# A change to a kernel

A Trainium2 kernel in Tile. Each change is traced through the code before it is run; then its result is given, and at the end why.

## The inputs

From the reference program:

~~~python
D_MODEL = 1024
BATCH = 1
SEQ = 512
DEPTH = 1
D_MIX = D_MODEL
D_A = D_MIX // 2
D_B = D_MIX - D_A
N_HEADS_A = 8
HEAD_DIM_A = D_A // N_HEADS_A
N_GROUPS_B = 8
GROUP_DIM_B = D_B // N_GROUPS_B
CHUNK = 128
CONV_WIDTH = 31
D_IN = 2 * D_A + 2 * D_B
D_FF = -(-8 * D_MODEL // (3 * 256)) * 256
N_MOD = 6
EPS = 1e-6
DEPTH_2 = 2
HEAD_DIM = 64
FOX_HEADS = 8
NSA_HEADS = 8
NSA_KV_GROUPS = 2
NSA_GROUP_SIZE = NSA_HEADS // NSA_KV_GROUPS
CMP_BLOCK = 32
CMP_STRIDE = 16
SLC_BLOCK = 64
N_SELECT = 16
WINDOW = 512
Q_BLOCK = 128
POOL_WINDOWS = (2, 4, 8, 16)
POOL_GROUP = D_MODEL // len(POOL_WINDOWS)
FFN_HIDDEN = -(-8 * D_MODEL // (3 * 256)) * 256
RMS_EPS = 1e-6
NEG_INF = -1e30
BIG = 1e30
N_EVEN = (DEPTH_2 + 1) // 2
N_ODD = DEPTH_2 // 2
MIX_WIDTH = (FOX_HEADS + NSA_HEADS) * HEAD_DIM
KV_DIM = NSA_KV_GROUPS * HEAD_DIM
IN_COLS = sum(IN_SIZES)
_drawn_inputs = setup_inputs
def setup_inputs(seed=0):
    out = dict(first_inputs(seed))
    for name, value in second_inputs(seed + 1).items():
        if name != "x":
            out[name + "_2"] = value
    return out
def setup_inputs(seed=0):
    import zlib
    import numpy as np
    out = dict(_drawn_inputs(seed))
    spreads = {}
    factors = {'b_in': 4.644, 'a_ln_g': 4.483, 'a_ln_b': 8.0, 'b_conv_b': 4.27, 'b_gn_b': 6.684}
    for name, (base, spread) in spreads.items():
        noise = np.random.default_rng([zlib.crc32(name.encode()), seed]).standard_normal(out[name].shape)
        drawn = base * np.exp(spread * noise) if base else spread * noise
        out[name] = __import__('jax').numpy.asarray(drawn.astype(out[name].dtype))
    for name, factor in factors.items():
        out[name] = (out[name] * factor).astype(out[name].dtype)
    return out
~~~

## The kernel

This version passes the check below. Parts that the changes do not touch are left out, as marked.

~~~python
from collections import deque
from contextlib import ExitStack
import concourse.bass as bass
import concourse.tile as tile
from concourse import mybir
from concourse._compat import with_exitstack
F32 = mybir.dt.float32
F32R = mybir.dt.float32r
AF = mybir.ActivationFunctionType
OP = mybir.AluOpType
AX = mybir.AxisListType
PSUM = bass.MemoryType.PSUM
P = 128
S = 512
D = 1024
KD = 8
# ... lines 17 to 19 left out
HS = 256
EPS = 1e-6
HALVES = ((0, 256), (256, 512))
FULL = ((0, 512),)
NB = 41
@with_exitstack
def body(ctx: ExitStack, tc: tile.TileContext, I: dict, out, dbg=None):
    nc = tc.nc
    cp = ctx.enter_context(tc.tile_pool(name="cp", bufs=1))
    ar = ctx.enter_context(tc.tile_pool(name="ar", bufs=NB))
    tp = ctx.enter_context(tc.tile_pool(name="tp", bufs=1))
    ps = ctx.enter_context(tc.tile_pool(name="ps", bufs=1, space=PSUM))
    V, G, SC, TE = nc.vector, nc.gpsimd, nc.scalar, nc.tensor
    def A(name, dt=F32):
        return ar.tile([P, 2, S], dt, tag="m", name=name)
    def T(name="t"):
        return tp.tile([P, S], F32, tag="t", name=name, bufs=4)
    def SQ():
        return tp.tile([P, S], F32, tag="sq", name="sq", bufs=3)
    def ACC():
        return tp.tile([P, S], F32, tag="acc", name="acc", bufs=3)
    def small(w, name):
        return tp.tile([P, w], F32, tag=f"sm{w}", name=name, bufs=6)
    def MM():
        return ps.tile([P, S], F32, tag="mm", name="mm", bufs=4)
    def ST():
        return ps.tile([P, S], F32, tag="st", name="st", bufs=2)
    def AXP():
        return ps.tile([P, S], F32, tag="ax", name="ax", bufs=2)
    def act(o, i, f=AF.Identity, **kw):
        return SC.activation(o, i, f, **kw)
    def stt(o, a, s, b, op0, op1):
        return V.scalar_tensor_tensor(o, a, s, b, op0=op0, op1=op1)
    def tt(o, a, b, op):
        return V.tensor_tensor(o, a, b, op=op)
    def ts(o, a, s, op, s2=None, op2=None):
        if op2 is None:
            return V.tensor_scalar(o, a, s, None, op0=op)
        return V.tensor_scalar(o, a, s, s2, op0=op, op1=op2)
    def dump(name, tiles):
        if dbg is not None and name in dbg:
            for k, t in enumerate(tiles):
                nc.sync.dma_start(dbg[name][:, k, :], t)
    ident = cp.tile([P, P], F32, name="ident")
    ones = cp.tile([P, P], F32, name="ones")
    epsc = cp.tile([P, 1], F32, name="epsc")
    V.memset(ones, 1.0)
    V.memset(epsc, EPS)
    G.affine_select(ident, ones, pattern=[[-1, P]], compare_op=OP.is_equal, fill=0.0, base=0, channel_multiplier=1)
    vecs = {}
    def flat(apx):
# ... lines 71 to 112 stand in the diff
        for ch in range(2):
            for b in range(2):
                for j in range(4):
                    TE.matmul(pq[32 * j:32 * j + 32, ch * HS:(ch + 1) * HS], lhsT=c32[:, 4 * b + j, :], rhs=sl[2 * ch + b][:, j, :],
                              start=(b == 0), stop=(b == 1))
        sb = T("adasb")
# ... lines 119 to 137 stand in the diff
            def v(t):
                return fl(t).rearrange("p (k m) -> p k m", k=kt)
            raw = A("raw")
# ... lines 141 to 154 stand in the diff
            self.ahead(self.look)
            return r
        def take_(self):
# ... lines 158 to 163 stand in the diff
        W.plan([(0, P, 0, n, rows_of(w, k0, kt, c0, n))], kt, n)
    w_in = I["w_in"][0]
    for c in range(4):
        plan_cols(w_in, 0, 8, 1024 + c * P, P)
        plan_cols(w_in, 0, 8, 1536 + c * P, P)
    for g in range(2):
        for b in range(2):
            plan_cols(w_in, 4 * b, 4, 512 + g * HS, HS)
    for c in range(4):
# ... lines 173 to 185 stand in the diff
            plan_cols(up, 0, 8, m * P, P)
        def dn(m, k0, kts):
            for kt in kts:
                plan_cols(down, k0, kt, m * P, P)
                k0 += kt
        for m in range(KF0 + 1):
            gu(m)
        for m in range(KD - 1):
            dn(m, 0, (7, 7))
        for m in range(KF0 + 1, KF):
            gu(m)
        dn(KD - 1, 0, (7, 7))
        for m in range(KD):
            dn(m, KF0, (8,))
    plan_ffn(I["w_ffn_in"][0][:, :FF], I["w_ffn_in"][0][:, FF:], I["w_ffn_out"][0])
    awi = I["attn_w_in_2"][0]
    FQ, FK, FV, FFG, NQ, KC, VC, KS, VS, KW, VW, NG = 0, 512, 1024, 1536, 1544, 2056, 2184, 2312, 2440, 2568, 2696, 2824
    plan_cols(awi, 0, 8, KC, P)
    plan_cols(awi, 0, 8, VC, P)
    plan_cols(awi, 0, 8, KS, P)
    plan_cols(awi, 0, 8, KW, P)
    for k0, kt in ((0, 3), (3, 3), (6, 2)):
        W.plan([(0, P, 0, 128, rows_of(awi, k0, kt, VS, 128)), (0, P, 128, 256, rows_of(awi, k0, kt, VW, 128)),
                (0, P, 256, 264, rows_of(awi, k0, kt, FFG, 8)), (0, P, 264, 288, rows_of(awi, k0, kt, NG, 24))], kt, 288)
    for p in range(4):
        W.plan([(0, P, 0, 64, rows_of(awi, 0, 8, NQ + 64 * p, 64)), (0, P, 64, 128, rows_of(awi, 0, 8, NQ + 256 + 64 * p, 64))], 8, P)
    for p in range(4):
        plan_cols(awi, 0, 8, FQ + P * p, P)
        plan_cols(awi, 0, 8, FK + P * p, P)
    for g in range(2):
        for b in range(2):
            plan_cols(awi, 4 * b, 4, FV + g * HS, HS)
    awo = I["attn_w_out_2"][0]
    for m in range(8):
        cs = slice(m * P, (m + 1) * P)
        prt = [(0, P, 0, P, awo[0:512, cs].rearrange("(k p) m -> p k m", p=P), 4, 8)]
        for g in range(2):
            prt.append((64 * g, 64 * g + 64, 0, P, awo[512 + 256 * g:768 + 256 * g, cs].rearrange("(k p) m -> p k m", p=64), 0, 4))
        W.plan(prt, 8, P)
    plan_ffn(I["ffn_w_gate_2"][0], I["ffn_w_up_2"][0], I["ffn_w_down_2"][0])
    for g in range(4):
        W.plan([(0, P, 0, 256, I["pool_w_2"][0, g].rearrange("(k p) m -> p k m", p=P))], 2, 256)
    plan_ffn(I["ffn_w_gate_2"][1], I["ffn_w_up_2"][1], I["ffn_w_down_2"][1])
    def wk(slabs):
        for wh, wl, kt in slabs:
            for k in range(kt):
                yield wh[:, k], wl[:, k]
    class Opd:
        def __init__(self, n, name, lazy=False):
            self.t = [None if lazy else A(name, F32R) for _ in range(n)]
        def mm3(self, o, k, wh, wl, c0, c1, start, stop):
            hh, hl = self.t[k][:, 0, c0:c1], self.t[k][:, 1, c0:c1]
            TE.matmul(o, lhsT=wh, rhs=hh, start=start, stop=False)
            TE.matmul(o, lhsT=wh, rhs=hl, start=False, stop=False)
            TE.matmul(o, lhsT=wl, rhs=hh, start=False, stop=stop)
        def put(self, k, t, c0, c1, shift=None, scale=None):
            hh, hl = self.t[k][:, 0, c0:c1], self.t[k][:, 1, c0:c1]
            if scale is not None:
                act(hh, t, AF.Copy, scale=scale)
                stt(hl, t, scale, hh.bitcast(F32), OP.mult, OP.subtract)
            elif shift is not None:
                act(hh, t, AF.Identity, bias=shift)
                stt(hl, t, shift, hh.bitcast(F32), OP.add, OP.subtract)
            else:
                act(hh, t, AF.Copy)
                tt(hl, t, hh.bitcast(F32), OP.subtract)
        def tok(self, k, i):
            return self.t[k][:, 0, i * P:(i + 1) * P], self.t[k][:, 1, i * P:(i + 1) * P]
    def mm_tile(o, op, slabs, c0, c1, k0=0):
        lst = list(wk(slabs))
        for k, (wh, wl) in enumerate(lst):
            op.mm3(o, k0 + k, wh, wl, c0, c1, k == 0, k == len(lst) - 1)
    def mm_tok(o, op, slabs, i):
        lst = list(wk(slabs))
        for k, (wh, wl) in enumerate(lst):
            th, tl = op.tok(k, i)
            TE.matmul(o, lhsT=th, rhs=wh, start=(k == 0), stop=False)
            TE.matmul(o, lhsT=tl, rhs=wh, start=False, stop=False)
            TE.matmul(o, lhsT=th, rhs=wl, start=False, stop=(k == len(lst) - 1))
    def rstd(acc, c0, c1, d):
        nt = (c1 - c0) // P
        pst = ST()
        for i in range(nt):
            TE.matmul(pst[:, i:i + 1], lhsT=acc[:, c0 + i * P:c0 + (i + 1) * P], rhs=ones[:, 0:1], start=True, stop=True)
        sd = small(4, "sd")
        act(sd[:, :nt], pst[:, :nt], AF.Sqrt, scale=1.0 / d, bias=epsc)
        rs = small(4, "rs")
# ... lines 273 to 287 stand in the diff
        else:
            q = SQ()
            act(q[:, c0:c1], src, AF.Square, **kw)
            tt(acc[:, c0:c1], acc[:, c0:c1], q[:, c0:c1], OP.add)
    def normed(hx, acc, c0, c1, g, shift):
        psb = stats(acc, c0, c1, D)
        for k in range(KD):
# ... lines 295 to 300 stand in the diff
        for i in range(4):
# ... lines 302 to 387 stand in the diff
            pst = ST()
            for i in range(nt):
                TE.matmul(pst[:, 2 * i:2 * i + 2], lhsT=q[:, i * P:(i + 1) * P],
                          rhs=blk.rearrange("p (e x) -> p e x", e=2)[:, :, 0], start=True, stop=True)
            sd = small(8, "sd8")
# ... lines 393 to 426 stand in the diff
    for g in range(2):
        sl = [W.take(), W.take()]
        for i in range(4):
            pv = MM()
            mm_tok(pv[:, :HS], hx, sl, i)
            t = T("vb")
# ... lines 433 to 441 stand in the diff
    vss = cp.tile([P, 4], F32, name="vss")
    for i in range(4):
        act(vt[i], vt[i], AF.Identity, bias=nmu[:, i:i + 1])
        q = SQ()
        act(q, vt[i], AF.Square, accum_out=vss[:, i:i + 1])
    act(vss, vss, AF.Sqrt, scale=1.0 / 512, bias=epsc)
    vrs = cp.tile([P, 4], F32, name="vrs")
    V.reciprocal(vrs, vss)
    uu = [A("uT"), A("uT")]
    uT = [uu[c // 2][:, c % 2] for c in range(4)]
    for c in range(4):
        sl = [W.take()]
# ... lines 454 to 509 stand in the diff
        left = {h: n_of for h in HALVES}
        for m, c0, c1 in seq:
            step(m, c0, c1)
            for h in HALVES:
                if c0 <= h[0] and h[1] <= c1:
                    left[h] -= 1
                    if left[h] == 0:
                        if h == HALVES[1]:
                            W.ahead(6)
                        close(*h)
    def lazy(per):
        cache = {}
        def get(m):
            if m not in cache:
                cache[m] = [W.take() for _ in range(per)]
            return cache[m]
        return get
    def gate_up_step(op, hid, get):
        def f(m, c0, c1):
            n = c1 - c0
            sl = get(m)
            if hid.t[m] is None:
                hid.t[m] = A("hid", F32R)
            pg, pu = MM(), MM()
            mm_tile(pg[:, :n], op, sl[:1], c0, c1)
            mm_tile(pu[:, :n], op, sl[1:], c0, c1)
            t = T("silu")
            act(t[:, :n], pg[:, :n], AF.Silu)
            p = T("prod")
# ... lines 539 to 545 stand in the diff
        for u in halved(range(3)):
# ... lines 547 to 552 stand in the diff
            dn0(m, o)
        for m in range(KD - 1):
            down0(m)
        for m in range(KF0 + 1, KF):
            gu(m, 0, S)
        down0(KD - 1)
        if mid is not None:
            mid()
        get2 = lazy(1)
        def down1(m, c0, c1):
            o = MM()
# ... lines 564 to 577 stand in the diff
            self.g, self.nxt = g, nxt
            self.accm = ACC()
            self.accx = None if last else ACC()
        def m(self, k, c0, c1):
            return self.mg[k // 2][:, k % 2, c0:c1]
        def close(self, c0, c1):
            psb = stats(self.accm, c0, c1, D)
            for k in range(0, KD, 2):
                t = T()
                for kk in range(k, k + 2):
                    stt(t[:, (kk - k) * HS:(kk - k + 1) * HS], self.m(kk, c0, c1), self.g[:, kk:kk + 1], psb, OP.mult, OP.mult)
                tt(X[:, k:k + 2, c0:c1], X[:, k:k + 2, c0:c1], t.rearrange("p (k t) -> p k t", k=2), OP.add)
                if self.accx is not None:
                    for kk in range(k, k + 2):
                        acc_sq(self.accx, kk == 0, X[:, kk, c0:c1], c0, c1)
            self.nxt(self.accx, c0, c1)
    def post_ffn(op, g, nxt, last=False, mid=None):
        st = {}
        def dn0(m, o):
            if "p" not in st:
                st["p"] = Post(g, nxt, last)
            act(st["p"].m(m, 0, S), o, AF.Copy)
        def dn1(m, o, c0, c1):
            p = st["p"]
            mv = p.m(m, c0, c1)
            tt(mv, mv, o, OP.add)
            acc_sq(p.accm, m == 0, mv, c0, c1)
        ffn(op, dn0, dn1, lambda c0, c1: st["p"].close(c0, c1), mid)
    def post_proj(mm, g, scale, nxt, one=False):
        p = Post(g, nxt)
        def step(m, c0, c1):
            o = MM()
            ov = o[:, :c1 - c0]
            mm(ov, m, c0, c1)
            if scale is None:
                act(p.m(m, c0, c1), ov, AF.Copy)
            else:
                act(p.m(m, c0, c1), ov, AF.Copy, scale=scale[:, m:m + 1])
            acc_sq(p.accm, m == 0, p.m(m, c0, c1), c0, c1)
        run(halved(range(KD)) if one else halved(range(4)) + halved(range(4, KD)), KD, step, p.close)
    nx = {}
    def to_norm(g, shift=None):
        nx["h"] = None
        def f(accx, c0, c1):
            if c0 == 0:
                nx["h"] = Opd(KD, "h")
            normed(nx["h"], accx, c0, c1, g, shift)
        return f
    accx = ACC()
    geto = lazy(1)
    def wout_step(m, c0, c1):
        o = MM()
        ov = o[:, :c1 - c0]
        mm_tile(ov, hy, geto(m), c0, c1)
# ... lines 632 to 644 stand in the diff
            stt(t[:, :n], X[:, k, c0:c1], gf[:, k:k + 1], psb, OP.mult, OP.mult)
# ... lines 646 to 652 stand in the diff
    ks, kw = kvt[:, 0], kvt[:, 1]
    t2 = A("t2")
    get4 = lazy(1)
    def evac_kv(m, o, c0, c1):
        if m >= 2:
            V.tensor_copy(kvt[:, m - 2, c0:c1], o)
            return
        rv = t2[:, m].rearrange("p (g t) -> p g t", g=2)
        ov = o.rearrange("p (t r) -> p r t", r=2)
        for g in range(2):
            for q in range(2):
                V.tensor_copy(rv[64 * q:64 * q + 64, g, c0 // 2:c1 // 2], ov[64 * g:64 * g + 64, q, :])
    for m, c0, c1 in halved(range(4)):
        o = MM()
        mm_tile(o[:, :HS], hu, get4(m), c0, c1)
        evac_kv(m, o[:, :HS], c0, c1)
    vsw = A("vsw")
    ffz = cp.tile([P, 4, 8], F32, name="ffz")
    gat = cp.tile([P, 4, 24], F32, name="gat")
    sl = [W.take() for _ in range(3)]
    for i in range(4):
        o = MM()
        mm_tok(o[:, :288], hu, sl, i)
        V.tensor_copy(vsw[:, i // 2, (i % 2) * HS:(i % 2 + 1) * HS], o[:, :HS])
        V.tensor_copy(ffz[:, i, :], o[:, 256:264])
        act(gat[:, i, :], o[:, 264:288], AF.Sigmoid)
    def pair_proj(dst, scale=None):
        o = MM()
        mm_tile(o, hu, [W.take()], 0, S)
        if scale is None:
            V.tensor_copy(dst, o)
        else:
            act(dst, o, AF.Copy, scale=scale)
    nqt = [A("nq"), A("nq")]
    nq = [nqt[p // 2][:, p % 2] for p in range(4)]
    for p in range(4):
        pair_proj(nq[p], -0.125)
    bfb = cp.tile([P, 8], F32, name="bfb")
    nc.scalar.dma_start(bfb, I["fox_b_f_2"].to_broadcast([P, 8]))
    lf = cp.tile([P, 4, 8], F32, name="lf")
    e1 = cp.tile([P, 4, 8], F32, name="e1")
    e2 = cp.tile([P, 4, 8], F32, name="e2")
    e3 = cp.tile([P, 4, 8], F32, name="e3")
    tt(ffz, ffz, bfb.unsqueeze(1).to_broadcast([P, 4, 8]), OP.add)
    ts(e1, ffz, 0.0, OP.min)
    ts(e2, ffz, 0.0, OP.max)
    tt(e2, e1, e2, OP.subtract)
    act(e2, e2, AF.Exp)
    ts(e3, e2, 1.0, OP.add)
    act(lf, e3, AF.Ln)
    tt(lf, e1, lf, OP.subtract)
    stt(e1, e3, 1.0, e2, OP.subtract, OP.subtract)
    V.reciprocal(e3, e3)
    tt(e1, e1, e3, OP.mult)
    tt(lf, lf, e1, OP.add)
    misc = A("misc")
    ut, crow = misc[:, 0], misc[:8, 1]
    G.memset(ut, 1.0)
    G.affine_select(ut[:, :P], ut[:, :P], pattern=[[1, P]], compare_op=OP.is_ge, fill=0.0, base=0, channel_multiplier=-1)
    pc = AXP()
    for j in range(4):
        TE.matmul(pc[:8, j * P:], lhsT=lf[:, j, :], rhs=ut[:, :S - j * P], start=(j == 0), stop=(j == 3))
    V.tensor_copy(crow, pc[:8, :])
    pt = AXP()
    for i in range(4):
        TE.transpose(pt[:, 8 * i:8 * i + 8], crow[:, i * P:(i + 1) * P], ident[:8, :8])
    nct = cp.tile([P, 4, 8], F32, name="nct")
    ts(nct.rearrange("p i h -> p (i h)"), pt[:, :32], -1.0, OP.mult)
    oneh = A("oneh")[:8].rearrange("p a (h x) -> p (a h) x", h=4)
# ... lines 722 to 724 left out
    G.iota(dist, pattern=[[-1, S]], base=384, channel_multiplier=1, allow_small_or_imprecise_dtypes=True)
    G.affine_select(dist, dist, pattern=[[-1, S]], compare_op=OP.is_ge, fill=1e33, base=384, channel_multiplier=1)
# ... lines 727 to 760 left out
    G.iota(dcm, pattern=[[P, 4], [-16, 32]], base=-31, channel_multiplier=1, allow_small_or_imprecise_dtypes=True)
    G.affine_select(dcm, dcm, pattern=[[P, 4], [-16, 32]], compare_op=OP.is_ge, fill=1e33, base=-31, channel_multiplier=1)
# ... lines 763 to 774 left out
        V.tensor_reduce(mn, lv, axis=AX.X, op=OP.min)
# ... lines 776 to 779 left out
        V.tensor_reduce(sm, lv, axis=AX.X, op=OP.add)
# ... lines 781 to 791 left out
    def parts(big_, sm_):
        f = big_.rearrange("p a c -> p (a c)")
        return [f[:, 0:512], f[:, 512:1024], sm_]
    def scores(u):
        q, k, r0, bias, gate = u
# ... lines 797 to 804 left out
        pv = [None] * 4
# ... lines 806 to 854 left out
        later.append(lambda p=p: pair_proj(fq[p], -0.125))
        later.append(lambda p=p: pair_proj(fk[p]))
# ... lines 857 to 868 left out
    for p in range(4):
        st = {}
# ... lines 871 to 895 left out
    for gi, (k, cmpb, p, br) in enumerate(groups):
# ... lines 897 to 900 left out
    def pv_pair(n):
        gi, bi, e, u, vf = units_[n]
        k, cmpb, p, br = groups[gi]
        first = bi == 0
# ... lines 905 to 938 left out
        G.iota(icnt, pattern=[[0, 4], [1, 16]], base=1, channel_multiplier=0, allow_small_or_imprecise_dtypes=True)
# ... lines 940 to 945 left out
        G.affine_select(bm, bm, pattern=[[0, 4], [1, HS]], compare_op=OP.is_ge, fill=0.0, base=0, channel_multiplier=-1)
# ... lines 947 to 956 left out
    def to_pool(accx, c0, c1):
        rs = rstd(accx, c0, c1, D)
# ... lines 959 to 984 left out
    def pool_mm(o, m, c0, c1):
        g, e = divmod(m, 2)
        wh, wl, _ = getp(g)[0]
        for kk in range(2):
            cs = slice(e * P, (e + 1) * P)
# ... lines 990 to 1021 left out
~~~

## The check

Each version is built for the chip and then run in the instruction-level simulator with its race detector on. The run must end, and the outputs must be finite and agree with the reference within bounds. A version can fail by a data race, a semaphore race, a deadlock, NaN or inf, wrong values, a read of memory that it has not written, or a refusal by the build. The simulator fills memory that was never written with NaN and refuses most reads of bytes that still belong to an earlier tile. Tile gives a tile its slot at its first write; tiles of one tag take their slots in the order in which the code first writes them, while other ready work may be reordered; a deadlock over slots is found when the kernel is built.

## Change 1, to the kernel above

~~~diff
--- before.py
+++ after.py
@@ -71,42 +71,43 @@
         n = len(apx.shape)
         letters = "abcde"[:n]
         return apx.rearrange(f"{' '.join(letters)} -> ({' '.join(letters)})") if n > 1 else apx
+    sel = cp.tile([P, 1], F32, name="sel")
+    V.tensor_reduce(sel, ident.rearrange("p (j r) -> p j r", j=4)[:, :, 0:1], axis=AX.XY, op=OP.add)
     def load_vecs(gi, grp):
         rt = T("rowt")
         r0 = 0
         for name, src, n in grp:
-            nc.scalar.dma_start(rt[r0:r0 + n, :P], flat(src).rearrange("(r p) -> r p", p=P))
+            nc.sync.dma_start(rt[r0:r0 + n, :P], flat(src).rearrange("(r p) -> r p", p=P))
             r0 += n
-        pt = AXP()
-        TE.transpose(pt[:, :r0], rt[:r0, :P], ident[:r0, :r0])
-        col = cp.tile([P, r0], F32, name=f"col{gi}")
-        V.tensor_copy(col, pt[:, :r0])
-        c0 = 0
-        for name, src, n in grp:
-            vecs[name] = col[:, c0:c0 + n]
-            c0 += n
-    load_vecs(0, [("c", I["c"], 8)])
+        def turn():
+            pt = ST()
+            TE.transpose(pt[:, :r0], rt[:r0, :P], ident[:r0, :r0])
+            col = cp.tile([P, r0], F32, name=f"col{gi}")
+            V.tensor_copy(col, pt[:, :r0])
+            c0 = 0
+            for name, src, n in grp:
+                vecs[name] = col[:, c0:c0 + n]
+                c0 += n
+        return turn
+    turn_c = load_vecs(0, [("c", I["c"], 8)])
     xt = []
     for i in range(4):
         a = A("xtok")
-        nc.scalar.dma_start(a, I["x"][0, i * P:(i + 1) * P, :].rearrange("p (j c) -> p j c", j=2))
+        nc.sync.dma_start(a, I["x"][0, i * P:(i + 1) * P, :].rearrange("p (j c) -> p j c", j=2))
         xt.append(a)
+    turn_1 = load_vecs(1, [("norm1", I["norm1_g"], 8), ("adab", I["ada_b"], 48), ("b_in", I["b_in"], 16)])
     ada = I["ada_w"][0]
-    def ada_load(w, c0, eng):
+    def ada_load(w, c0):
         sl = []
         for ch in range(2):
             for b in range(2):
                 a = A("adaw").rearrange("p a c -> p (a c)").rearrange("p (k m) -> p k m", k=4)
                 cs = slice(c0 + ch * HS, c0 + (ch + 1) * HS)
-                eng.dma_start(a, w[b * S:(b + 1) * S, cs].rearrange("(k p) m -> p k m", p=P))
+                nc.sync.dma_start(a, w[b * S:(b + 1) * S, cs].rearrange("(k p) m -> p k m", p=P))
                 sl.append(a)
         return sl
-    ada0 = [ada_load(ada, S * p, nc.sync) for p in range(4)]
-    load_vecs(1, [("norm1", I["norm1_g"], 8), ("adab", I["ada_b"], 48), ("b_in", I["b_in"], 16)])
     cact = cp.tile([P, KD], F32, name="cact")
-    act(cact, vecs["c"], AF.Silu)
     c32 = cp.tile([P, KD, 32], F32, name="c32")
-    V.tensor_copy(c32, cact.unsqueeze(2).to_broadcast([P, KD, 32]))
     mod = cp.tile([P, 64], F32, name="mod")
     def ada_pair(sl, col, bias):
         pq = MM()
@@ -119,19 +120,18 @@
         act(sb, pq, AF.Copy)
         pt = ST()
         for j in range(4):
-            TE.transpose(pt[:, j * P:(j + 1) * P], sb[:, j * P:(j + 1) * P], ident)
-        rd = small(4, "rd")
-        V.tensor_reduce(rd, pt.rearrange("p (j q r) -> p j q r", j=4, q=4)[:, :, :, 0], axis=AX.X, op=OP.add)
-        tt(mod[:, col:col + 4], rd, bias, OP.add)
+            TE.matmul(pt[:, j:j + 1], lhsT=sb[:, j * P:(j + 1) * P], rhs=sel, start=True, stop=True)
+        tt(mod[:, col:col + 4], pt[:, :4], bias, OP.add)
     X = cp.tile([P, KD, S], F32, name="X")
     class Weights:
         def __init__(self, look):
             self.look = look
-            self.specs, self.ready, self.done = [], [], 0
+            self.specs, self.loaded, self.ready, self.done = [], [], [], 0
+            self.pool = False
         def plan(self, parts, kt, ncols):
-            self.specs.append((parts, kt, ncols))
-        def _emit(self):
-            parts, kt, ncols = self.specs[self.done]
+            self.specs.append((parts, kt, ncols, self.pool))
+        def load(self):
+            parts, kt, ncols, pool = self.specs[self.done]
             n = kt * ncols
             def fl(t):
                 return t.rearrange("p a c -> p (a c)")[:, :n]
@@ -141,14 +141,20 @@
             for (p0, p1, c0, c1, src, *ks) in parts:
                 k0, k1 = ks or (0, kt)
                 nc.sync.dma_start(v(raw)[p0:p1, k0:k1, c0:c1], src)
-            wh = A("wh", F32R)
-            wl = A("wl", F32R)
-            act(fl(wh), fl(raw), AF.Copy)
-            tt(fl(wl), fl(raw), fl(wh).bitcast(F32), OP.subtract)
-            self.ready.append((v(wh), v(wl), kt))
             self.done += 1
+            def split():
+                wh = A("wh", F32R)
+                wl = A("wl", F32R)
+                act(fl(wh), fl(raw), AF.Copy)
+                (G if pool else V).tensor_tensor(fl(wl), fl(raw), fl(wh).bitcast(F32), op=OP.subtract)
+                self.ready.append((v(wh), v(wl), kt))
+            self.loaded.append(split)
+        def _emit(self):
+            if not self.loaded:
+                self.load()
+            self.loaded.pop(0)()
         def ahead(self, n):
-            while self.done < len(self.specs) and len(self.ready) < n:
+            while (self.done < len(self.specs) or self.loaded) and len(self.ready) < n:
                 self._emit()
         def take(self):
             r = self.take_()
@@ -158,6 +164,7 @@
             self.ahead(1)
             return self.ready.pop(0)
     W = Weights(3)
+    W.pool = True
     def rows_of(w, k0, kt, c0, n):
         return w[k0 * P:(k0 + kt) * P, c0:c0 + n].rearrange("(k p) m -> p k m", p=P)
     def plan_cols(w, k0, kt, c0, n):
@@ -173,13 +180,7 @@
         plan_cols(w_in, 0, 8, c * P, P)
     for m in range(8):
         plan_cols(I["w_out"][0], 0, 8, m * P, P)
-    def plan_down(down, k0, k1):
-        for m in range(KD):
-            a = k0
-            while a < k1:
-                kt = min(7 if k1 - k0 == 14 else 8, k1 - a)
-                plan_cols(down, a, kt, m * P, P)
-                a += kt
+    W.pool = False
     def plan_ffn(gate, up, down):
         def gu(m):
             plan_cols(gate, 0, 8, m * P, P)
@@ -273,15 +274,11 @@
         V.reciprocal(rs[:, :nt], sd[:, :nt])
         return rs
     def stats(acc, c0, c1, d):
-        n = c1 - c0
-        nt = n // P
         rs = rstd(acc, c0, c1, d)
-        dg = T("dg")
-        tt(dg[:, :n].rearrange("p (i t) -> p i t", i=nt), ident.unsqueeze(1).to_broadcast([P, nt, P]),
-           rs[:, :nt].unsqueeze(2).to_broadcast([P, nt, P]), OP.mult)
         psb = ST()
-        TE.matmul(psb[:, :n], lhsT=ones, rhs=dg[:, :n], start=True, stop=True)
-        return psb[:, :n]
+        for i in range((c1 - c0) // P):
+            TE.matmul(psb[:, i * P:(i + 1) * P], lhsT=rs[:, i:i + 1].to_broadcast([P, P]), rhs=ident, start=True, stop=True)
+        return psb[:, :c1 - c0]
     def acc_sq(acc, first, src, c0, c1, **kw):
         if first:
             act(acc[:, c0:c1], src, AF.Square, **kw)
@@ -295,6 +292,22 @@
             t = T()
             stt(t[:, :c1 - c0], X[:, k, c0:c1], g[:, k:k + 1], psb, OP.mult, OP.mult)
             hx.put(k, t[:, :c1 - c0], c0, c1, None if shift is None else shift[:, k:k + 1])
+    adaw = [None] * 4
+    W.load()
+    W.load()
+    for p in (0, 2):
+        adaw[p] = ada_load(ada, S * p)
+    W.load()
+    W.load()
+    for p in (1, 3):
+        adaw[p] = ada_load(ada, S * p)
+    turn_2 = load_vecs(2, [("cw", I["b_conv_w"], 124)])
+    turn_3 = load_vecs(3, [("norm2", I["norm2_g"], 8), ("normf", I["norm_f_g"], 8), ("conv_b", I["b_conv_b"], 4), ("gn_g", I["b_gn_g"], 4),
+                           ("gn_b", I["b_gn_b"], 4), ("ona", I["out_norm_a_g"], 4), ("onb", I["out_norm_b_g"], 4), ("lng", I["a_ln_g"], 4),
+                           ("lnb", I["a_ln_b"], 4), ("psc", I["pool_scale_2"], 8), ("adafb", I["ada_f_b"], 16), ("pe", I["nsa_cmp_pe_2"], 32)])
+    turn_c()
+    act(cact, vecs["c"], AF.Silu)
+    V.tensor_copy(c32, cact.unsqueeze(2).to_broadcast([P, KD, 32]))
     acc = ACC()
     for k in range(KD):
         pt = AXP()
@@ -302,86 +315,71 @@
             TE.transpose(pt[:, i * P:(i + 1) * P], xt[i][:, k // 4, (k % 4) * P:(k % 4 + 1) * P], ident)
         V.tensor_copy(X[:, k, :], pt)
         acc_sq(acc, k == 0, X[:, k, :], 0, S)
-    for p in range(4):
-        ada_pair(ada0[p], 4 * p, vecs["adab"][:, 4 * p:4 * p + 4])
-    W.ahead(4)
+    rsx = ACC()
+    act(rsx, stats(acc, 0, S, D), AF.Copy)
+    turn_1()
     g1 = cp.tile([P, KD], F32, name="g1")
-    stt(g1, mod[:, 8:16], 1.0, vecs["norm1"], OP.add, OP.mult)
     hx = Opd(KD, "h")
-    for c0, c1 in HALVES:
-        normed(hx, acc, c0, c1, g1, mod[:, 0:8])
-    dump("h1", [hx.t[k][:, 0].bitcast(F32) for k in range(KD)])
-    load_vecs(2, [("cw", I["b_conv_w"], 124)])
-    load_vecs(3, [("norm2", I["norm2_g"], 8), ("normf", I["norm_f_g"], 8), ("conv_b", I["b_conv_b"], 4),
-                  ("gn_g", I["b_gn_g"], 4), ("gn_b", I["b_gn_b"], 4), ("ona", I["out_norm_a_g"], 4), ("onb", I["out_norm_b_g"], 4),
-                  ("psc", I["pool_scale_2"], 8), ("adafb", I["ada_f_b"], 16), ("pe", I["nsa_cmp_pe_2"], 32)])
-    load_vecs(4, [("ng2", I["norm_g_2"], 64)])
-    c_vb = A("cvb")
-    c_vb2 = A("cvb2")
-    bvb, lng, lnb = c_vb[:, 0], c_vb[:, 1], c_vb2[:, 0]
-    nc.scalar.dma_start(bvb, I["b_in"][0:1, 512:1024].to_broadcast([P, S]))
-    nc.scalar.dma_start(lng, I["a_ln_g"].to_broadcast([P, S]))
-    nc.scalar.dma_start(lnb, I["a_ln_b"].to_broadcast([P, S]))
-    bs = c_vb2[:, 1].rearrange("p (h t) -> p h t", h=4)
-    for e in range(2):
-        srcb = I["a_spatial_b"][0].rearrange("(h e) t -> e h t", e=2)[e:e + 1].to_broadcast([64, 4, P])
-        nc.scalar.dma_start(bs[64 * e:64 * e + 64], srcb)
-    wsr = A("wsr")
-    wsT = A("wsT")
-    nc.scalar.dma_start(wsr.rearrange("p a (h s) -> p (a h) s", h=4), I["a_spatial_w"][0].rearrange("h t s -> t h s"))
-    G.affine_select(wsr, wsr, pattern=[[0, 8], [-1, P]], compare_op=OP.is_ge, fill=0.0, base=0, channel_multiplier=1)
-    for b in range(2):
-        pt = AXP()
-        for h in range(4):
-            TE.transpose(pt[:, h * P:(h + 1) * P], wsr[:, b, h * P:(h + 1) * P], ident)
-        act(wsT[:, b], pt, AF.Copy)
-    blk = cp.tile([P, P], F32, name="blk")
-    G.memset(blk, 0.0)
-    for e in range(2):
-        G.memset(blk[64 * e:64 * e + 64, 64 * e:64 * e + 64], 1.0 / 64)
+    def front(q):
+        for p in (q, q + 2):
+            ada_pair(adaw[p], 4 * p, vecs["adab"][:, 4 * p:4 * p + 4])
+        ks = slice(4 * q, 4 * q + 4)
+        stt(g1[:, ks], mod[:, 8 + 4 * q:12 + 4 * q], 1.0, vecs["norm1"][:, ks], OP.add, OP.mult)
+        for k in range(4 * q, 4 * q + 4):
+            t = T()
+            stt(t, X[:, k], g1[:, k:k + 1], rsx, OP.mult, OP.mult)
+            hx.put(k, t, 0, S, mod[:, k:k + 1])
     bg = deque()
     def pump(n):
         for _ in range(min(n, len(bg))):
             bg.popleft()()
-    adaq = deque([(ada, 2048 + S * p, 16 + 4 * p, ("adab", 16 + 4 * p)) for p in range(8)] +
+    adaq = deque([(ada, S * p, 4 * p, ("adab", 4 * p)) for p in (4, 5, 6, 7, 8, 9, 10, 11)] +
                  [(I["ada_f_w"], S * p, 48 + 4 * p, ("adafb", 4 * p)) for p in range(4)])
     adal = deque()
     def ada_next(load):
         if load and adaq:
             w, c0, col, b = adaq.popleft()
-            adal.append((ada_load(w, c0, nc.sync), col, b))
+            adal.append((ada_load(w, c0), col, b))
         elif not load and adal:
             sl, col, (bn, b0) = adal.popleft()
             ada_pair(sl, col, vecs[bn][:, b0:b0 + 4])
-    bin_ = vecs["b_in"]
-    cw = vecs["cw"].rearrange("p (t c) -> p t c", c=4)
+    blk = cp.tile([P, P], F32, name="blk")
+    G.memset(blk, 0.0)
+    for e in range(2):
+        G.memset(blk[64 * e:64 * e + 64, 64 * e:64 * e + 64], 1.0 / 64)
     accB = ACC()
     cv = [A("cv"), A("cv")]
     yb = [cv[c // 2][:, c % 2] for c in range(4)]
-    def conv(c, y, a1, c0, c1):
-        a0 = yb[c]
-        st = []
+    gl = [A("glu"), A("glu")]
+    glu = [gl[c // 2][:, c % 2] for c in range(4)]
+    def conv(c, c0, c1):
+        y = glu[c]
+        a = []
         def first():
-            ts(a0[:, c0:c1], y[:, c0:c1], cw[:, 30, c:c + 1], OP.mult, vecs["conv_b"][:, c:c + 1], OP.add)
-            a = max(c0, 1)
+            a.extend((AXP(), AXP()))
+            ts(a[0][:, c0:c1], y[:, c0:c1], cw[:, 30, c:c + 1], OP.mult, vecs["conv_b"][:, c:c + 1], OP.add)
+        def second():
+            b = max(c0, 1)
             if c0 == 0:
-                G.memset(a1[:, 0:1], 0.0)
-            ts(a1[:, a:c1], y[:, a - 1:c1 - 1], cw[:, 29, c:c + 1], OP.mult)
-        st.append(first)
+                V.memset(a[1][:, 0:1], 0.0)
+            ts(a[1][:, b:c1], y[:, b - 1:c1 - 1], cw[:, 29, c:c + 1], OP.mult)
+        st = [first, second]
         for lag in range(2, 31):
             def tap(lag=lag):
-                d = a0 if lag % 2 == 0 else a1
-                a = max(c0, lag)
-                stt(d[:, a:c1], y[:, a - lag:c1 - lag], cw[:, 30 - lag, c:c + 1], d[:, a:c1], OP.mult, OP.add)
+                d = a[lag % 2]
+                b = max(c0, lag)
+                stt(d[:, b:c1], y[:, b - lag:c1 - lag], cw[:, 30 - lag, c:c + 1], d[:, b:c1], OP.mult, OP.add)
             st.append(tap)
         def fin():
             n = c1 - c0
             nt = n // P
-            v = a0[:, c0:c1]
-            z = a1[:, c0:c1]
-            tt(v, v, z, OP.add)
+            v = yb[c][:, c0:c1]
+            act(v, a[0][:, c0:c1], AF.Copy)
+            tt(v, v, a[1][:, c0:c1], OP.add)
             pm = ST()
             TE.matmul(pm[:, :n], lhsT=blk, rhs=v, start=True, stop=True)
+            z_ = T("z")
+            z = z_[:, :n]
             tt(z, v, pm[:, :n], OP.subtract)
             q = SQ()
             act(q[:, :n], z, AF.Square)
@@ -393,34 +391,68 @@
             act(sd[:, :2 * nt], pst[:, :2 * nt], AF.Sqrt, bias=epsc)
             rs = small(8, "rs8")
             V.reciprocal(rs[:, :2 * nt], sd[:, :2 * nt])
-            pb = AXP()
-            for e in range(2):
-                dg = T("dgc")
-                tt(dg[:, :n].rearrange("p (i t) -> p i t", i=nt), ident.unsqueeze(1).to_broadcast([P, nt, P]),
-                   rs[:, :2 * nt].rearrange("p (i e) -> p i e", e=2)[:, :, e:e + 1].to_broadcast([P, nt, P]), OP.mult)
-                TE.matmul(pb[64 * e:64 * e + 64, :n], lhsT=ones[:, 0:64], rhs=dg[:, :n], start=True, stop=True)
+            pb = ST()
+            for i in range(nt):
+                for e in range(2):
+                    TE.matmul(pb[64 * e:64 * e + 64, i * P:(i + 1) * P], lhsT=rs[:, 2 * i + e:2 * i + e + 1].to_broadcast([P, 64]), rhs=ident,
+                              start=True, stop=True)
             tt(z, z, pb[:, :n], OP.mult)
             act(v, z, AF.Silu, scale=vecs["gn_g"][:, c:c + 1], bias=vecs["gn_b"][:, c:c + 1])
             acc_sq(accB, c == 0, v, c0, c1)
         st.append(fin)
         return st
-    for c in range(4):
+    def glu_out(c, pv, pg):
+        sg = T("sg")
+        act(sg, pg, AF.Sigmoid, bias=bin_[:, 12 + c:13 + c])
+        stt(glu[c], pv, bin_[:, 8 + c:9 + c], sg, OP.add, OP.mult)
+    front(0)
+    W.ahead(4)
+    sl = [W.take_() for _ in range(4)]
+    wave = [MM() for _ in range(4)]
+    for q in range(2):
+        if q:
+            front(1)
+            W.ahead(3)
+        for o, (wh, wl, _) in (zip(wave, sl) if q else ()):
+            for k in range(4, 8):
+                hx.mm3(o, k, wh[:, k], wl[:, k], 0, S, False, k == 7)
+        for k in (() if q else range(4)):
+            for o, (wh, wl, _) in zip(wave, sl):
+                hx.mm3(o, k, wh[:, k], wl[:, k], 0, S, k == 0, False)
+    bin_ = vecs["b_in"]
+    turn_2()
+    turn_3()
+    cw = vecs["cw"].rearrange("p (t c) -> p t c", c=4)
+    for c in range(2):
+        glu_out(c, wave[2 * c], wave[2 * c + 1])
+    for c in range(2):
+        bg.extend(conv(c, 0, S))
+    bvs = A("bvs")
+    bvb, bs = bvs[:, 0], bvs[:, 1]
+    nc.sync.dma_start(bvb, I["b_in"][0:1, 512:1024].to_broadcast([P, S]))
+    bs = bs.rearrange("p (h t) -> p h t", h=4)
+    for e in range(2):
+        nc.sync.dma_start(bs[64 * e:64 * e + 64], I["a_spatial_b"][0].rearrange("(h e) t -> e h t", e=2)[e:e + 1].to_broadcast([64, 4, P]))
+    wsr = A("wsr")
+    wsT = A("wsT")
+    nc.sync.dma_start(wsr.rearrange("p a (h s) -> p (a h) s", h=4), I["a_spatial_w"][0].rearrange("h t s -> t h s"))
+    G.affine_select(wsr, wsr, pattern=[[0, 8], [-1, P]], compare_op=OP.is_ge, fill=0.0, base=0, channel_multiplier=1)
+    turn_4 = load_vecs(4, [("ng2", I["norm_g_2"], 64)])
+    pump(6)
+    for c in (2, 3):
         sv, sg_ = [W.take()], [W.take()]
-        ya = A("glu")
-        y = ya[:, 0]
-        for c0, c1 in (HALVES if c == 0 else FULL):
-            n = c1 - c0
-            pv, pg = MM(), MM()
-            mm_tile(pv[:, :n], hx, sv, c0, c1)
-            mm_tile(pg[:, :n], hx, sg_, c0, c1)
-            sg = T("sg")
-            act(sg[:, :n], pg[:, :n], AF.Sigmoid, bias=bin_[:, 12 + c:13 + c])
-            stt(y[:, c0:c1], pv[:, :n], bin_[:, 8 + c:9 + c], sg[:, :n], OP.add, OP.mult)
-        bg.extend(conv(c, y, ya[:, 1], 0, S))
-        pump(12 if c else 0)
+        pv, pg = MM(), MM()
+        mm_tile(pv, hx, sv, 0, S)
+        pump(5)
+        mm_tile(pg, hx, sg_, 0, S)
+        glu_out(c, pv, pg)
+        pump(9)
         ada_next(True)
-        if c:
+        if c == 3:
             ada_next(False)
+    for c0, c1 in HALVES:
+        for c in (2, 3):
+            bg.extend(conv(c, c0, c1))
     vv = [A("vt"), A("vt")]
     vt = [vv[i // 2][:, i % 2] for i in range(4)]
     vsum = cp.tile([P, 4, 2], F32, name="vsum")
@@ -433,9 +465,20 @@
             tt(t[:, :HS], pv[:, :HS], bvb[:, g * HS:(g + 1) * HS], OP.add)
             act(vt[i][:, g * HS:(g + 1) * HS], t[:, :HS], AF.Gelu, accum_out=vsum[:, i, g:g + 1])
             pump(3)
-            if i % 2 == 1:
-                ada_next(False)
-                ada_next(True)
+        ada_next(False)
+        ada_next(True)
+    for b in range(2):
+        pt = ST()
+        for h in range(4):
+            TE.transpose(pt[:, h * P:(h + 1) * P], wsr[:, b, h * P:(h + 1) * P], ident)
+        act(wsT[:, b], pt, AF.Copy)
+    turn_4()
+    pr = ST()
+    for h in range(8):
+        hp, e = divmod(h, 2)
+        TE.matmul(pr[64 * e:64 * e + 64, hp * P:(hp + 1) * P], lhsT=ones[:, :64], rhs=wsT[:, h // 4, (h % 4) * P:(h % 4 + 1) * P], start=True, stop=True)
+    for hp in range(4):
+        stt(bs[:, hp], pr[:, hp * P:(hp + 1) * P], vecs["lnb"][:, hp:hp + 1], bs[:, hp], OP.mult, OP.add)
     nmu = cp.tile([P, 4], F32, name="nmu")
     V.tensor_reduce(nmu, vsum, axis=AX.X, op=OP.add)
     ts(nmu, nmu, -1.0 / 512, OP.mult)
@@ -454,56 +497,41 @@
         pu = MM()
         mm_tile(pu, hx, sl, 0, S)
         act(uT[c], pu, AF.Gelu, bias=bin_[:, c:c + 1])
-        stt(vt[c], vt[c], vrs[:, c:c + 1], lng, OP.mult, OP.mult)
-        tt(vt[c], vt[c], lnb, OP.add)
-        pump(6)
+        act(vt[c], vt[c], AF.Copy, scale=vrs[:, c:c + 1])
+        pump(7)
         ada_next(False)
-        ada_next(True)
+        if c < 2:
+            ada_next(True)
     accA = ACC()
     for hp in range(4):
-        pm = AXP()
+        pm = MM()
         for c in range(4):
             for e in range(2):
                 h = 2 * hp + e
                 TE.matmul(pm[64 * e:64 * e + 64, c * P:(c + 1) * P], lhsT=vt[c][:, h * 64:h * 64 + 64],
                           rhs=wsT[:, h // 4, (h % 4) * P:(h % 4 + 1) * P], start=True, stop=True)
         t = T("sp")
-        tt(t.rearrange("p (c t) -> p c t", c=4), pm.rearrange("p (c t) -> p c t", c=4),
-           bs[:, hp].unsqueeze(1).to_broadcast([P, 4, P]), OP.add)
+        stt(t.rearrange("p (c t) -> p c t", c=4), pm.rearrange("p (c t) -> p c t", c=4), vecs["lng"][:, hp:hp + 1],
+            bs[:, hp].unsqueeze(1).to_broadcast([P, 4, P]), OP.mult, OP.add)
         tt(uT[hp], uT[hp], t, OP.mult)
         acc_sq(accA, hp == 0, uT[hp], 0, S)
         pump(4)
-        ada_next(False)
-        ada_next(True)
     dump("ya", uT)
-    hy = Opd(KD, "hy")
-    for c0, c1 in HALVES:
-        psb = stats(accA, c0, c1, 512)
-        for k in range(4):
-            t = T()
-            stt(t[:, :HS], uT[k][:, c0:c1], vecs["ona"][:, k:k + 1], psb, OP.mult, OP.mult)
-            hy.put(k, t[:, :HS], c0, c1)
-        pump(6)
-        ada_next(False)
-        ada_next(True)
-    while bg:
-        pump(8)
-        ada_next(False)
-        ada_next(True)
-    while adal or adaq:
-        ada_next(True)
-        ada_next(False)
-    dump("yb", yb)
     g2 = cp.tile([P, KD], F32, name="g2")
     stt(g2, mod[:, 32:40], 1.0, vecs["norm2"], OP.add, OP.mult)
     gf = cp.tile([P, KD], F32, name="gf")
-    stt(gf, mod[:, 56:64], 1.0, vecs["normf"], OP.add, OP.mult)
-    for c0, c1 in HALVES:
-        psb = stats(accB, c0, c1, 512)
+    hy = Opd(KD, "hy")
+    def hy_put(k0, acc_, src, g, c0, c1):
+        psb = stats(acc_, c0, c1, 512)
         for k in range(4):
             t = T()
-            stt(t[:, :HS], yb[k][:, c0:c1], vecs["onb"][:, k:k + 1], psb, OP.mult, OP.mult)
-            hy.put(4 + k, t[:, :HS], c0, c1)
+            n = c1 - c0
+            stt(t[:, :n], src[k][:, c0:c1], g[:, k:k + 1], psb, OP.mult, OP.mult)
+            hy.put(k0 + k, t[:, :n], c0, c1)
+    hy_put(0, accA, uT, vecs["ona"], *HALVES[0])
+    pump(max(0, len(bg) - 64))
+    hy_put(4, accB, yb, vecs["onb"], *HALVES[0])
+    hy_put(0, accA, uT, vecs["ona"], *HALVES[1])
     def halved(ms):
         return [(m, c0, c1) for c0, c1 in HALVES for m in ms]
     def run(seq, n_of, step, close, before_b=None):
@@ -539,7 +567,7 @@
             tt(p[:, :n], t[:, :n], pu[:, :n], OP.mult)
             hid.put(m, p[:, :n], c0, c1)
         return f
-    def ffn(op, dn0, dn1, close, mid=None):
+    def ffn(op, dn0, dn1, close, mid=None, each=None):
         hid = Opd(KF, "hid", lazy=True)
         get = lazy(2)
         gu = gate_up_step(op, hid, get)
@@ -547,6 +575,8 @@
             gu(*u)
         for m in range(3, KF0 + 1):
             gu(m, 0, S)
+            if each is not None:
+                each(m)
         def down0(m):
             o = MM()
             mm_tile(o, hid, [W.take(), W.take()], 0, S)
@@ -564,14 +594,14 @@
             mm_tile(o[:, :c1 - c0], hid, get2(m), c0, c1, KF0)
             dn1(m, o[:, :c1 - c0], c0, c1)
         run([(m, 0, S) for m in range(3)] + halved(range(3, KD)), KD, down1, close)
-    def plain_ffn(op, gate, nxt):
+    def plain_ffn(op, gate, nxt, each):
         accx = ACC()
         def dn0(m, o):
             stt(X[:, m], o, gate[:, m:m + 1], X[:, m], OP.mult, OP.add)
         def dn1(m, o, c0, c1):
             stt(X[:, m, c0:c1], o, gate[:, m:m + 1], X[:, m, c0:c1], OP.mult, OP.add)
             acc_sq(accx, m == 0, X[:, m, c0:c1], c0, c1)
-        ffn(op, dn0, dn1, lambda c0, c1: nxt(accx, c0, c1))
+        ffn(op, dn0, dn1, lambda c0, c1: nxt(accx, c0, c1), each=each)
     class Post:
         def __init__(self, g, nxt, last=False):
             self.mg = [A("mg") for _ in range(4)]
@@ -632,13 +662,22 @@
         stt(X[:, m, c0:c1], ov, mod[:, 16 + m:17 + m], X[:, m, c0:c1], OP.mult, OP.add)
         acc_sq(accx, m == 0, X[:, m, c0:c1], c0, c1)
     n2 = to_norm(g2, mod[:, 24:32])
-    run(halved(range(4)) + halved(range(4, KD)), KD, wout_step, lambda c0, c1: n2(accx, c0, c1))
+    def wout_close(c0, c1):
+        n2(accx, c0, c1)
+        if c0 == 0:
+            hy_put(4, accB, yb, vecs["onb"], *HALVES[1])
+    def wout_pump(m, c0, c1):
+        wout_step(m, c0, c1)
+        pump(8)
+    run(halved(range(KD)), KD, wout_pump, wout_close)
+    dump("yb", yb)
     dump("x1", [X[:, k] for k in range(KD)])
     ng2 = vecs["ng2"].rearrange("p (l i k) -> p l i k", l=2, i=4)
     def to_block2(accx, c0, c1):
         psb = stats(accx, c0, c1, D)
         if c0 == 0:
             nx["h"], nx["acc"] = Opd(KD, "h"), ACC()
+            stt(gf, mod[:, 56:64], 1.0, vecs["normf"], OP.add, OP.mult)
         for k in range(KD):
             t = T()
             n = c1 - c0
@@ -646,7 +685,12 @@
             act(X[:, k, c0:c1], t[:, :n], AF.Identity, bias=mod[:, 48 + k:49 + k])
             acc_sq(nx["acc"], k == 0, X[:, k, c0:c1], c0, c1)
         normed(nx["h"], nx["acc"], c0, c1, ng2[:, 0, 0], None)
-    plain_ffn(nx["h"], mod[:, 40:48], to_block2)
+    def ada_rest(m):
+        if m < 9:
+            ada_next(True)
+        if 3 < m < 10:
+            ada_next(False)
+    plain_ffn(nx["h"], mod[:, 40:48], to_block2, ada_rest)
     dump("xf", [X[:, k] for k in range(KD)])
     hu = nx["h"]
     kvt = A("kvt")
~~~

### Trace

1. The hunks in order.
- Setup: adds `sel` (cp, [P,1]). `load_vecs` moves to the sync queue and returns `turn`, which takes an ST bank instead of AXP. `ada_load` loses its engine argument.
- `ada_pair`: four transposes and a reduce become four N=1 matmuls against `sel` into `pt` (tag "st").
- `Weights`: split into `load` and `split`, with a per-spec `pool` flag choosing G or V for the low half.
- `plan_down` removed; `W.pool` turned off before the FFN plans.
- `stats`: `dg` removed, replaced by broadcast-lhsT matmuls against `ident`.
- New load order: `adaw`, four `W.load()`, `turn_2`, `turn_3`, `turn_c`.
- `rsx` (tag "acc"), `front(q)`, and `wave` (four tiles of tag "mm").
- `conv` accumulates in two AXP banks; `glu` becomes paired tiles; `z` is a T tile.
- `lng`/`lnb` become columns folded into `bs` through `pr`.
- `hy_put`, `wout_pump`, `wout_close`, `ada_rest`: ada and conv work moved later.

2. `sel`: `ident` viewed as [P,4,32], element 0 of each group, summed over both free axes. Row p gets 1 exactly when p is 0, 32, 64 or 96. In `ada_pair`, `pq[32*j:32*j+32]` holds 32 equal rows per j because `c32` repeats the vector 32 times. A matmul with `lhsT=sb[:, j*P:(j+1)*P]`, `rhs=sel` gives for column m the sum of rows 0, 32, 64, 96. The old code summed `[:, :, :, 0]` over q, the same four. `ident` is written before `sel`. The four outputs are separate columns of one bank, each with start and stop, and none accumulates later. Values agree.

3. `stats`: out[m, t] = sum over p of rs[p, i] * ident[p, t] = rs[t, i], for every m. The same broadcast as before.

4. Do the deferred rows fit tag "t" (bufs=4)? `load_vecs` 0, 1, 2, 3 take all four. `turn_c()` and `turn_1()` run before `front(0)`, freeing two. `front` writes "adasb" and T tiles through those two, and needs neither `turn_2` nor `turn_3`. Row counts are 8, 72, 124 and 100, all at most 128. `vecs["c"]`, `vecs["adab"]` and `vecs["norm1"]` are set before use. This closes.

5. `Weights`: `W.load()` runs after every `plan`, so `self.specs[self.done]` exists. Four loads fill `loaded`; `W.ahead(4)` pops them in order; `take_` is called four times without look-ahead. The G subtraction reads and writes SBUF only, which is legal for GpSimd. Tag "m" at that point: 4 xtok, 4 raw and 16 adaw are 24 of 41, and `h` and the split halves add at most 16 while others free. This closes.

6. PSUM tag "mm": `ps.tile([P, S], F32, tag="mm", name="mm", bufs=4)`. Who first writes "mm" tiles, in code order?
- `front(0)` runs `for p in (q, q + 2)`, so p = 0 and 2. Each `ada_pair` has `pq = MM()`, matmuls into it and `act(sb, pq, AF.Copy)`. Two tiles, released after their copies.
- `wave = [MM() for _ in range(4)]`; the tiles take slots at first write.
- q = 0: the zip loop iterates over `()`. The second loop runs k = 0..3 and, for each of four `o`, `hx.mm3(o, k, ..., k == 0, False)`. All four wave tiles are first written, filling the four slots, with groups left open.
- q = 1: `front(1)` comes before any further wave matmul. It runs p = 1 and 3, and `ada_pair(adaw[1], 4, ...)` again does `pq = MM()` with a first write. This is a fifth live "mm" tile.

7. Can a wave tile be released before that write? Its later accessors are `hx.mm3(o, k, ...)` for k = 4..7 in q = 1, and then `glu_out(c, wave[2*c], wave[2*c+1])`, whose `act(sg, pg, ...)` and `stt(glu[c], pv, ...)` read it. Release waits for all of them. Do the k = 4..7 matmuls depend on the new `pq`? They read `hx.t[4..7]`, written only in `front(1)` by `hx.put(k, t, 0, S, mod[:, k:k + 1])`. Column `mod[:, 4:8]` is written by `tt(mod[:, col:col + 4], pt[:, :4], bias, OP.add)` with col = 4, from `sb`, from `pq` of p = 1. In addition `g1[:, 4:8]` needs `mod[:, 12:16]` from p = 3.

8. The cycle: `pq` of p = 1 waits for an "mm" slot; a slot waits for a wave tile's release; the release waits for k = 4..7; those wait for `hx.t[4]`; that waits for `mod[:, 4]`; that waits for `pq` of p = 1. Could reordering escape it? First writes within a tag follow code order, so p = 1 cannot pass ahead of the wave's four first writes. Even if only the fourth wave tile were delayed, it precedes `pq` in the order. The cycle holds on every schedule.

9. Could `pq` live in another tag? The line `pq = MM()` stands unchanged in the diff's context, and the `ada_pair` hunk changes only `pt`. `MM` has four buffers, and the other four banks belong to "st" (2) and "ax" (2).

10. Remaining places, briefly. `conv` holds both AXP banks until `fin`; the next conv's `first` follows it in `bg`, and no other AXP user is interleaved in the printed stretch. Its V operands have one PSUM input each (`d` with `y` in SBUF, `v` with `a[1]`), inside the limit of one PSUM tensor input that the Trainium skill's PSUM page gives for VectorE.

11. The layer-norm fold: W(v·g + b) + bs = g·Wv + b·rowsum(W) + bs. `pr` contracts `ones` with `wsT` over s, giving rowsum per t for each head's 64 partitions; `lng` and `lnb` columns hp match channels 128·hp + p. This agrees.

12. Ada queue: 12 entries; six loaded and six processed by the end of the `uT` loop, giving columns 16..39, so `g2`, which reads 32..39, is served. `ada_rest` loads at m = 3..8 and processes at 4..9, before `gf` and the gate read columns 40..63, provided KF0 is at least 9; its line is left out.

13. Conv leftovers: the second halves of channels 2 and 3 are 2·32 = 64 stages, matching `len(bg) - 64`; `wout_pump` runs 8 stages for each of 8 steps before `wout_close` at c0 = 0. That closes.

14. Weighing: values and operands traced above agree, and no illegal operand was found. The one fault is the "mm" slot cycle of steps 6 to 8, independent of schedule and met when slots are assigned at the build, before any instruction runs. The forecast is a deadlock over PSUM slots.

Verdict before the run: it deadlocks (chance of passing: 4 in 100).

### Result

The version deadlocked.

~~~text
DeadlockException: Deadlock detected!
Tile mm_398 (needed by I-399, InstMatmult from kernel.py::117) is waiting for a slot of tag 'mm' (without tag= or offset=, a tile's tag is its name) of pool 'ps' (bufs=4); all of that tag's slots are held by mm_346, mm_347, mm_348, mm_349.
If the tiles on a line above must be live at the same time, raise bufs= for their tag or give some of them another tag.
  line 1062, in kernel: with tile.TileContext(nc) as tc:
~~~

## Trying a fix

Steps 6 to 8 found it: line 117 is the matmul of `ada_pair`, `mm_398` its `pq` in `front(1)`, and `mm_346` to `mm_349` the four open `wave` tiles filling bufs=4. `pq` needs a bank outside "mm"; `ST` frees its banks promptly, while `conv` holds both `AXP` banks.

~~~diff
--- before.py
+++ after.py
@@ -111,5 +111,5 @@
     mod = cp.tile([P, 64], F32, name="mod")
     def ada_pair(sl, col, bias):
-        pq = MM()
+        pq = ST()
         for ch in range(2):
             for b in range(2):
~~~

With `pq` in "st", `front(1)` can finish while the wave keeps its four banks. Each pair now first writes two "st" tiles, `pq` then `pt`; `pq` ends at the copy into `sb`, so two buffers suffice, and no printed "st" tile stays live across an `ada_pair` call that its release needs. The bank total stays eight. The remaining risk is a fault hidden behind the build failure, such as the 41 slots of "m" or a value tied to the left-out `KF0`. Chance of passing: 86 in 100.

The patched version passed the check.

The pass confirms that the circle over "mm" was the fault of the build and that no second one stood behind it; it does not prove each hunk alone, and the patched version was not run on a chip. The patch cures the fault. It gives up a bank choice: the `pq` of every `ada_pair` call now shares two "st" banks with `stats`, `conv` and the `turn` transposes. All calls go through the one line, so no other place needs mending.

## Why change 1 failed

The rule comes from the check: a tile takes its slot at its first write, in code order within a tag, and when all slots of the tag are held it waits until an earlier tile of that tag is released. If every slot is held by an open accumulator that needs the new tile, directly or through other tiles, none of the slots can be released. In the earlier passing kernel the four `ada_pair` calls on `ada0` ran before any projection opened, and the later ones ran between projections.

On a chip. The build stops while the instructions are being ordered, so no program exists and nothing reaches a chip.

The trace in hindsight. The forecast was right, by the right cause, and the pass of the patched version bears it out. Recounting gives 72 and 100 rows, 64 conv stages, and six modulation loads and six uses before `g2`; these agree. Step 1 has a slip: it says `lng` is folded into `bs`, but only `lnb` is, while `lng` scales `pm` in the `stt`. Its load order is also loose: the code issues two `W.load()` calls, then p = 0 and 2, then two more, then p = 1 and 3. Step 9 says the `ada_pair` hunk "changes only `pt`"; it also drops `rd` and rewrites the final `tt`, while `pq = MM()` does stand unchanged, so its conclusion holds. Step 12 left KF0 open, though `dn(m, 0, (7, 7))` followed by `dn(m, KF0, (8,))` points to 14, above the 9 needed. The first result settled only the slot question; the patched version ran to the end with the rest of the change in place, which agrees with steps 2 to 5 and 10 to 13 without testing any of them alone.

To carry over. When a change holds several accumulators open across a later producer step, count the slots of their tag and check whether that step takes a tile of the same tag before the accumulators can close.
